# A change to a kernel

A Trainium2 kernel in raw Bass. Each change is traced through the code before it is run; then its result is given, and at the end why.

## The inputs

From the reference program:

~~~python
D_MODEL = 1024
BATCH = 1
SEQ = 512
DEPTH = 1
CHUNK = 64
N_MEM = 256
HEAD_DIM = 64
D_MIX = D_MODEL
FOX_HEADS = D_MIX // 2 // HEAD_DIM
CHK_HEADS = D_MIX // 2 // HEAD_DIM
D_FOX = FOX_HEADS * HEAD_DIM
D_CHK = CHK_HEADS * HEAD_DIM
LEFT_CHUNKS = 8
BAND = (LEFT_CHUNKS + 1) * CHUNK
MAX_REL = 128
N_REL = 2 * MAX_REL + 1
Q_BLOCK = 128
MEM_HEADS = 4
MEM_HEAD_DIM = D_MODEL // MEM_HEADS
D_FF = 4 * D_MODEL
EPS = 1e-6
D_IN = 3 * D_FOX + FOX_HEADS + 3 * D_CHK
DEPTH_2 = 2
N_MIXERS = 2
CONV_WIDTH = 31
HGRN_HEADS = 8
HGRN_DK = D_MODEL // HGRN_HEADS
HGRN_DV = D_MODEL // HGRN_HEADS
FORGET_DIM = HGRN_HEADS * HGRN_DK
D_FF_2 = 4 * D_MODEL
N_CONV_LAYERS = (DEPTH_2 + 1) // 2
N_HGRN_LAYERS = DEPTH_2 // 2
_drawn_inputs = setup_inputs
def setup_inputs(seed=0):
    out = dict(first_inputs(seed))
    for name, value in second_inputs(seed + 1).items():
        if name != "x":
            out[name + "_2"] = value
    return out
def setup_inputs(seed=0):
    import zlib
    import numpy as np
    out = dict(_drawn_inputs(seed))
    spreads = {}
    factors = {'norm1_g_2': 6.932,
     'norm2_g_2': 3.176,
     'ada_b_2': 4.649,
     'conv_dw_b_2': 25.792,
     'conv_ln_g_2': 8.0,
     'conv_ln_b_2': 45.76,
     'hgrn_lb_logits_2': 8.0,
     'hgrn_gn_g_2': 8.0}
    for name, (base, spread) in spreads.items():
        noise = np.random.default_rng([zlib.crc32(name.encode()), seed]).standard_normal(out[name].shape)
        drawn = base * np.exp(spread * noise) if base else spread * noise
        out[name] = __import__('jax').numpy.asarray(drawn.astype(out[name].dtype))
    for name, factor in factors.items():
        out[name] = (out[name] * factor).astype(out[name].dtype)
    return out
~~~

## The kernel

This version passes the check below. Parts that the changes do not touch are left out, as marked.

~~~python
import itertools
from contextlib import ExitStack
import numpy as np
import concourse.bass as bass
from concourse import mybir
F = mybir.dt.float32
FR = mybir.dt.float32r
U32 = mybir.dt.uint32
ALU = mybir.AluOpType
ACT = mybir.ActivationFunctionType
AX = mybir.AxisListType
ADD, MUL, SUB, MAX, MIN = ALU.add, ALU.mult, ALU.subtract, ALU.max, ALU.min
T = 512
KB = 8
# ... lines 15 to 29 left out
for _name, _w in [("mix_pre", 8), ("bf", 1), ("eps", 1), ("mix_out", 8), ("mix_post", 8), ("mem_kv", 8), ("mem_pre", 8), ("mem_post", 8),
                  ("ff_pre", 8), ("ff_post", 8), ("n1", 16), ("n2", 16), ("ada_b", 96), ("dw", 8 * TAPS),
# ... lines 32 to 40 left out
    def up(self, *key, by=1):
        self.value += by
        self.of[key] = self.value
        return self.sem, by
    def at(self, *key):
        return self.sem, self.of[key] if self.counted else 0
# ... lines 47 to 49 left out
    def wait_ge(self, sem, value):
        if self.e is not None and self.met.get(id(sem), 0) < value:
            self.met[id(sem)] = value
            self.e.wait_ge(sem, value)
# ... lines 54 to 56 left out
    def wait_ge(self, sem, value):
        return self
# ... lines 59 to 63 left out
    def put(self, i, *events):
        self.free.append((i, events))
# ... lines 66 to 127 left out
class Schedule:
# ... lines 129 to 131 left out
        self.lin, self.obk, self.tmps = Slots(6), Slots(2), Slots(NTMP)
# ... lines 133 to 137 left out
    def do(self, kind, **kw):
        kw["kind"] = kind
        self.items.append(kw)
# ... lines 141 to 222 left out
    def seam(self, tag, name, k0, c0, src, ev, norm):
        n = self.take(name, k0, c0 + 128 * (KB - 2), 256)
        scale = norm["scale"](0)
        for half in range(2):
            for m in range(2):
# ... lines 228 to 230 left out
                for k in range(0, KB, 2):
                    self.do("lin", nc=256, src=src, half=half, split=False, parts=[p], ks=(k, k + 1))
                    yield 0.25
                    if half and m == 0 and k == 2:
                        norm["close"](0)
# ... lines 236 to 242 left out
                self.lin.put(b, *((*e, *cols(half)[1]) for e in ev(tag, j, b, half)))
                if half and m == 0:
                    next(scale)
                    next(scale)
        run(scale)
    def fresh_tm(self, tag, name, k0, c0, src, ev, between):
        n = self.take(name, k0, c0, 256, ahead=False)
        parts = []
        for i in range(4):
            b, after = self.lin.get()
            parts.append(dict(i=i, b=b, after=after, key=("lin", tag, i)))
        self.do("lin_tm", n=n, src=src, parts=parts[:2], ks=range(3), half=0)
        between()
        self.highs(n + NSPLIT)
        self.do("lin_tm", n=n, src=src, parts=parts[:2], ks=range(3, KB), half=0)
        self.do("lin_tm", n=n, src=src, parts=parts[2:], ks=range(KB), half=1)
        self.piece_done[n] = parts[-1]["key"]
        for p in parts:
            self.lin.put(p["b"], *ev(tag, p["i"], 0, p["b"], p["key"]))
    def linear_tm(self, tag, name, k0, c0, ncols, src, ev, width=T, keep=False):
        for c in range(0, ncols, 256):
            n = self.take(name, k0, c0 + c, 256, keep=keep)
            for i in range(width // 128):
                b, after = self.lin.get()
                parts = [dict(i=i, b=b, after=after, key=("lin", tag, c, i))]
                self.do("lin_tm", n=n, src=src, parts=parts, ks=range(4))
                yield 1.0
                if i == 1:
                    self.lows(1 if keep else 99)
                self.do("lin_tm", n=n, src=src, parts=parts, ks=range(4, KB))
                if i == width // 128 - 1:
                    self.piece_done[n] = parts[0]["key"]
                self.lin.put(b, *ev(tag, i, c, b, parts[0]["key"]))
                yield 1.0
    def square(self, tag, j, blk, after, last=False, by="pool", half=None):
        if last:
            s, free = self.tmps.get() if half != 1 else (self.tail[0], ())
            self.tail = (s, ("act", "sq", tag, j))
            self.do("square", tag=tag, j=j, blk=blk, s=s, after=after, free=free, add=None, half=half)
            return
        if self.nsq == 0:
            self.do("square", tag=tag, j=j, blk=blk, s=None, after=after, free=self.acc, add=None, half=None)
            self.acc = (("act", "sq", tag, j),)
        else:
            s, free = self.tmps.get() if half != 1 else (self.part[0], ())
            self.do("square", tag=tag, j=j, blk=blk, s=s, after=after, free=free, add=self.acc, by=by, half=half)
            self.to_add = dict(tag=tag, j=j, s=s, add=self.acc)
            if half == 0:
                self.part = (s, ((by, "acc", tag, j, 0),))
                return
            self.tmps.put(s, (by, "acc", tag, j))
            self.acc = ((by, "acc", tag, j),)
        self.nsq += 1
    def close(self, tag, size, busy=0, out=None):
        b, after = self.lin.get()
        total, tail, key = self.acc, self.tail, ("mm", "sum", tag)
        self.tail = None
        if tail is not None:
# ... lines 301 to 307 stand in the diff
            self.do("busy", tag=tag, n=busy, b=b, after=after)
            self.lin.put(b, ("mm", "busy", tag))
            self.acc = (("mm", "busy", tag),)
    def close_half(self, tag, size, half, out=None):
        b, after = self.lin.get()
        key, tail = ("mm", "sum", tag), self.tail
        self.do("close", tag=tag, size=size, b=b, after=after, total=self.acc if half else self.part[1], tail=tail, key=key,
                rstd_free=() if half else self.rstd_free, out=out, half=half)
        self.lin.put(b, ("act", "ln", tag) if half else ("act", "ln", tag, 0))
        if half:
            self.tail = None
            self.tmps.put(tail[0], key)
            self.acc, self.nsq = (key,), 0
    def softmax(self, us, add):
        for u in us:
            u["c"] = 4 * (self.ncol % 16)
            self.ncol += 1
        self.do("soft_max", us=us, add=add)
        yield
        self.do("soft_exp", us=us, add=add)
        yield
        self.do("soft_div", us=us, add=add)
    def pair(self, g, p, rows):
        blk, id_ = 4 * g + p, (g, p, rows[-1])
        if rows[0] == 0:
            self.ob[g, p] = self.obk.get()
        o, ofree = self.ob[g, p]
        heads = [[dict(g=g, h=2 * p + x, i=i, w=128 * (i + 1), c0=128 * (i * (i + 1) - rows[0] * (rows[0] + 1)) // 2,
                       pb=64 * x, id=(g, 2 * p + x, i), pid=id_, sc=self.chead[g, 2 * p + x]) for i in rows]
                 for x in range(2)]
        us = [u for both in zip(*heads) for u in both]
        wait = []
        for units in heads:
            b, free = self.lin.get()
            wait += free
            for u in units:
                u["b"] = b
        self.do("scores", us=us, blk=blk, id=id_, after=wait)
        for units in heads:
            slot, free = self.lslots.get()
            for u in units:
                u["l"], u["lfree"] = slot, free
                self.do("bias", u=u)
        yield
        steps = self.softmax(us, True)
        next(steps)
        for units in heads:
            self.lin.put(units[0]["b"], ("dve", "max", units[-1]["id"]))
        yield
        yield from steps
        yield
        for units in heads:
            b, free = self.lin.get()
            for u in units:
                u["b2"] = b
                self.do("turn", u=u, after=free if u is units[0] else ())
            self.lslots.put(units[0]["l"], ("mm", "turn", units[-1]["id"]))
        yield
        for x, units in enumerate(heads):
            slot, free = self.pslots.get()
            for u in units:
                u["p"] = slot
            self.do("turned", u=units[-1], pfree=free, w=sum(u["w"] for u in units))
            self.lin.put(units[0]["b2"], ("act" if x else "dve", "turned", units[-1]["id"]))
        yield
        self.do("values", us=us, g=g, o=o, id=id_, last=[units[-1] for units in heads], ofree=ofree if rows[0] == 0 else ())
        for units in heads:
            self.pslots.put(units[0]["p"], ("mm", "out", id_))
        if rows[-1] == 3:
            self.do("heads", blk=blk, o=o, id=id_)
# ... lines 378 to 383 stand in the diff
            self.chead[0, h] = 2 * (p % 2) + h % 2
            self.do("decay", h=h, sc=self.chead[0, h], n=p // 2 + 1,
                    cfree=(("pool", "bias", (0, h - 4, 3)),) if p > 1 else ())
    def rels(self, p):
        for h in (2 * p, 2 * p + 1):
            self.chead[1, h] = h % 2
            self.do("rel", h=h, sc=h % 2, after=(("dve", "max", (1, h - 2, 3)) if p else ("pool", "bias", (0, h + 4, 3)),))
    def pairs(self):
        self.do("rows")
        self.tmps.put(self.gate_slots[0], ("rows",))
        self.decays(0)
        for g in range(2):
            for p in range(4):
                if g == 0 and p < 3:
                    self.decays(p + 1)
                elif g == 0:
                    self.rels(0)
                else:
                    if p:
                        self.rels(p)
                    for h in (2 * p, 2 * p + 1):
                        self.do("rel_mask", h=h, sc=h % 2)
                for rows in ((0, 1), (2,), (3,)):
                    yield self.pair(g, p, rows)
    def post_pre(self, tag, nxt, src):
        self.close(tag, 1024, busy=BUSY)
        add = {}
        for j in range(KB):
            self.do("post", tag=tag, src=src, j=j, rb=None, z=None)
            if j:
                self.do("pre_lo", tag=tag, nxt=nxt, j=j - 1)
            self.do("post_x", tag=tag, src=src, j=j, pool=False, z=None)
            self.do("pre_hi", tag=tag, nxt=nxt, j=j)
            if j < 4:
                self.to_add = None
                self.square(nxt, j, ("xT", j), (self.x_event(tag, j),), by="dve")
                add[j + 2], self.to_add = self.to_add, None
            if add.get(j) is not None:
                self.do("add_square", **add[j])
        self.do("pre_lo", tag=tag, nxt=nxt, j=KB - 1)
        def rest():
            for j in range(4, KB):
                self.square(nxt, j, ("xT", j), (self.x_event(tag, j),))
        self.beside = rest
        self.rstd_free = (("dve", "post", tag, KB - 1),)
    def x_event(self, tag, j):
        pool = tag == "ff_post" and j in BY_POOL
        return ("pool" if pool else "dve", "x", tag, j)
    def join_part(self, j):
        for kind, key in (("cross", ("dve", "cross")), ("gsq", ("act", "gsq"))):
            s, free = self.tmps.get() if j else (None, ())
            self.do(kind, j=j, s=s, free=free)
            if j == KB - 1:
                self.tails[kind] = s
            elif j:
                self.tmps.put(s, ("dve" if kind == "cross" else "pool", kind + "_sum", j))
    def join(self):
# ... lines 441 to 445 left out
        self.lin.put(by, ("act", "ln", "ff_post"))
# ... lines 447 to 449 left out
        b, after = self.lin.get()
# ... lines 451 to 462 left out
        for j in range(KB):
            s, free = self.tmps.get()
            self.do("mod", tag="c1", j=j, s=s, half=None, after=(*free, self.x_event("ff_post", j)))
# ... lines 466 to 469 left out
            if j == 2:
                self.tmps.put(w, ("act", "ln", "c1"))
        self.lin.put(rb, ("dve", "post", "ff_post", KB - 1))
        self.rstd_free = (("dve", "mod", "c1", KB - 1),)
    def scale(self, tag, before, half):
        end = (0,) if half == 0 else ()
        held = None
        for j in range(KB):
            s, free = self.tmps.get()
            self.do("mod", tag=tag, j=j, s=s, half=half,
                    after=(*free, (*self.x_event(before, j), *(end if j >= KB - 2 else ()))))
# ... lines 481 to 489 left out
    def half_norm(self, tag, before):
# ... lines 491 to 493 left out
        return dict(close=lambda half: self.close_half(tag, 1024, half), scale=lambda half: self.scale(tag, before, half),
                    second=second)
    def ffn(self, tag, w1, r1, w2, r2, src, scaled, ev2, between=None, norm=None):
# ... lines 497 to 507 left out
        for q in range(4):
            yield from self.linear((tag, 1, q), w1, r1, 1024 * q, 1024, src, to_hidden(q),
                                   before=(lambda: self.close(tag, 1024)) if scaled and q == 0 else None,
# ... lines 511 to 515 left out
    def to_x(self, tag, gate, before, last, part=0):
        def ev(t, j, b, half=None):
            key = ("dve", "x", tag if last else (tag, part), j)
            self.do("resid", tag=tag, part=part, lin=t, gate=gate, j=j, b=b, half=half, key=key,
                    after=(self.x_event(before, j) if part == 0 else ("dve", "x", (tag, part - 1), j),))
# ... lines 521 to 524 left out
    def build(self):
        do = self.do
# ... lines 527 to 542 left out
        b, after = self.lin.get()
# ... lines 544 to 563 left out
        def close_first():
# ... lines 565 to 567 left out
            self.close("mix", 1024)
# ... lines 569 to 633 left out
        for j in range(KB):
            if j == 2:
                self.close("chk", 512)
# ... lines 637 to 660 left out
        queries = (self.linear("mq", "w_mq", 0, 0, 1024, ("h", "mem_pre"), to_mq,
                        before=lambda: self.close("mem_pre", 1024), fresh=4, hold=5))
# ... lines 663 to 691 left out
        outward = self.linear("w_mo", "w_mo", 0, 0, 1024, ("h", "mo"), to_block("mem_post"), fresh=2, step=1)
# ... lines 693 to 698 left out
        self.post_pre("mem_post", "ff_pre", "ymix")
# ... lines 700 to 733 left out
        run(weave(self.ffn("ff_pre", "w_ff1", 0, "w_ff2", 0, ("h", "ff_pre"), True, to_y), ada(CHUNKS[0]), RM, start=-12.0))
# ... lines 735 to 880 left out
        self.tmps.put(s2, ("act", "ln", "ln"))
        b, after = self.lin.get()
# ... lines 883 to 1035 left out
        for h in range(KB - 1):
            size = 12 + (8 if h in values_at else 4 * len(gates_at[h])) - (lead if h == 0 else 0)
            alongside(scan(h), self.paced(beside_scan(h)) if h else first, [size / sum(pace) * p for p in pace])
# ... lines 1039 to 1087 left out
        run(self.ffn("mlp2", "mlp1", 1024, "mlp2", 4096, ("h", "m2"), False, to_last, between=m2["second"],
                     norm=dict(close=close_final, scale=scale_final)))
        close_final(1)
        run(scale_final(1))
def build_program(nc, a):
    plan = Schedule()
    with ExitStack() as ctx:
# ... lines 1095 to 1111 left out
        s_mm = Flag(sem("s_psum_ready"))
        s_whi, s_wlo, s_wlo_pool = (Flag(sem(f"s_weight_{n}")) for n in ("high", "low", "low_by_pool"))
        s_hi, s_lo = Flag(sem("s_block_high")), Flag(sem("s_block_low"))
        s_act, s_dve, s_pool = Flag(sem("s_act_tile")), Flag(sem("s_dve_tile")), Flag(sem("s_pool_tile"))
# ... lines 1116 to 1132 left out
        banks = [ctx.enter_context(nc.psum_tensor(f"bank{i}", [128, T], F)) for i in range(8)]
# ... lines 1134 to 1144 left out
        with ExitStack() as st:
            st.enter_context(nc.sbuf_tensor("keep", [128, 26, T], F))
            mP = sb(st, "mP", [128, 2, 2, T])
        with ExitStack() as st:
# ... lines 1149 to 1152 left out
            xsq = sb(st, "xsq", [128, T])
# ... lines 1154 to 1189 left out
        def by_pool(n):
            name, k0, c0, nc_ = plan.pieces[n]
# ... lines 1192 to 1196 left out
        def piece(n):
            name, k0, c0, nc_ = plan.pieces[n]
# ... lines 1199 to 1205 left out
        def first_half(x):
            name, k0, c0, nc_ = plan.pieces[0]
# ... lines 1208 to 1210 left out
        GAIN = {"mem_pre": "mem_pre", "ff_pre": "ff_pre", "mix_post": "mix_post", "mem_post": "mem_post",
# ... lines 1212 to 1217 left out
        def copied(blk):
            return LANDED * sum(16 if direct(i) else 4 for i in range(blk % 2, blk + 1, 2))
# ... lines 1220 to 1228 left out
        def event(ev):
            if ev[0] == "x":
                return s_x[ev[1]], LANDED
            if ev[0] == "rows":
                return s_rows, LANDED
            return flags[ev[0]].at(*ev[1:])
# ... lines 1235 to 1249 left out
        def half(h, g, plane, c0, ln):
            return view(hX, 2048 * (h % 2) + 512 * plane + c0, [[2 * g, ln // (2 * g)], [g + 512, 2], [1, g]])
        def tensor_program(pe):
            mm = pe.e.matmul
            for it in plan.items:
                kind = it["kind"]
                for ev in it.get("after", ()) if kind in ("scores", "turn", "mscores", "mturn", "mvalues", "close",
# ... lines 1257 to 1318 left out
                elif kind == "close" and it["total"] is not None:
# ... lines 1320 to 1327 left out
                    m.then_inc(*s_mm.up("sum", it["tag"], *end))
# ... lines 1329 to 1512 left out
        def scalar_program(act):
# ... lines 1514 to 1518 left out
                    act.e.preload_act_table_set(name)
            tables(ROOT)
            for i in range(4):
                act.e.dma_start(xT[:, 2 * i:2 * i + 2, :], a["x"][:, 2 * i:2 * i + 2, :]).then_inc(s_x[i], LANDED)
                if i == 0:
                    act.e.dma_start(*first_half(1)).then_inc(s_first[1], LANDED)
            for it in plan.items:
                kind = it["kind"]
                if kind == "weight_hi":
                    n = it["n"]
                    if n >= len(plan.pieces):
                        continue
                    r, s, w = piece(n)
                    act.wait_ge(*landed(n))
                    if n >= NSPLIT:
                        act.wait_ge(*s_mm.at(*plan.piece_done[n - NSPLIT]))
                    for x, c in enumerate((slice(0, w // 2), slice(w // 2, w))):
                        do(wH[:, s, c], raw[:, r, c], ACT.Copy).then_inc(*s_whi.up(n, x))
                elif kind == "first_hi":
                    q = it["q"]
                    c = slice(512 * q, 512 * q + 512)
                    act.wait_ge(s_first[q // 2], LANDED)
                    do(wH[:, 0, c], raw[:, 0, c], ACT.Copy).then_inc(*s_whi.up(0, q))
                elif kind == "split0":
                    j = it["j"]
                    act.wait_ge(s_x[j // 2], LANDED)
                    act.wait_ge(s_vec0, LANDED)
                    do(hH[:, j, :], xT[:, j, :], ACT.Copy, scale=vc("mix_pre", j)).then_inc(*s_hi.up("mix", j))
                elif kind == "square":
                    for ev in it["free"]:
                        act.wait_ge(*event(ev))
                    out = nacc[:] if it["s"] is None else tmp[:, it["s"], :]
                    c, end = cols(it["half"])
                    for ev in it["after"]:
                        act.wait_ge(*event((*ev, *end)))
                    do(out[:, c], block(*it["blk"])[:, c], ACT.Square).then_inc(*s_act.up("sq", it["tag"], it["j"], *end))
                elif kind == "close_rows":
                    out = small[:, 224:228]
                    act.wait_ge(*s_mm.at("rows", it["tag"]))
                    act.wait_ge(s_vec0, LANDED)
                    do(out, banks[it["b"]][:, 0:4], ACT.Ln, bias=vc("eps", 0), scale=1.0 / 1024).then_inc(
                        *s_act.up("rows", it["tag"]))
                    act.wait_ge(*s_act.at("rows", it["tag"]))
                    do(out, out, ACT.Exp, scale=-0.5).then_inc(*s_act.up("row_rstd", it["tag"]))
                elif kind == "close":
                    r = rstd[:]
                    if it["tag"] == "fox":
                        r = yr[:]
                        act.wait_ge(*s_pool.at("bias", (0, 7, 3)))
                    else:
                        for ev in it["rstd_free"]:
                            act.wait_ge(*event(ev))
                    root = banks[it["out"][0]][:] if it["out"] else r
                    for ev in it["out"][1] if it["out"] else ():
                        act.wait_ge(*event(ev))
                    c, end = cols(it["half"])
                    act.wait_ge(*event((*it["key"], *end)))
                    do(r[:, c], banks[it["b"]][:, c], ACT.Ln, bias=vc("eps", 0), scale=1.0 / it["size"]).then_inc(
# ... lines 1577 to 1585 stand in the diff
                elif kind == "out" and it["by"] == "act":
                    store(act, it)
                elif kind == "out_gain":
                    j = it["j"]
                    act.wait_ge(*s_act.at("sq", "m2x", j))
                    do(xT[:, j, :], xT[:, j, :], ACT.Copy, scale=vc("final", j)).then_inc(*s_act.up("out_gain", j))
                elif kind == "gsq":
                    j = it["j"]
                    for ev in it["free"]:
                        act.wait_ge(*event(ev))
                    act.wait_ge(*s_dve.at("y", 3, j))
                    if j == 0:
                        act.wait_ge(*s_dve.at("ada", CHUNKS[0][-1], KB - 1, 1))
                    do(tmp[:, it["s"], :] if j else qsum, yff[:, j, :], ACT.Square, scale=vc("ff_post", j)).then_inc(
                        *s_act.up("gsq", j))
                elif kind == "join":
                    for ev in it["rstd_free"]:
                        act.wait_ge(*event(ev))
                    act.wait_ge(*s_mm.at("join", "y"))
                    do(rstd[:], banks[it["by"]][:], ACT.Ln, bias=vc("eps", 0), scale=1.0 / 1024).then_inc(
                        *s_act.up("ln", "ff_post"))
                    for ev in it["root_free"]:
                        act.wait_ge(*event(ev))
                    for ev in it["sum_free"]:
                        act.wait_ge(*event(ev))
                    act.wait_ge(*s_act.at("ln", "ff_post"))
                    do(tmp[:, it["w"], :], rstd[:], ACT.Exp, scale=-0.5).then_inc(*s_act.up("root", "ff_post"))
                    do(banks[it["rb"]][:], rstd[:], ACT.Exp, scale=-0.5).then_inc(*s_act.up("rstd", "ff_post"))
                    act.wait_ge(*s_act.at("rstd", "ff_post"))
                    act.wait_ge(*s_dve.at("join", 4))
                    do(rstd[:], tmp[:, it["w"], :], ACT.Ln, bias=vc("eps", 0), scale=1.0 / 1024).then_inc(
                        *s_act.up("ln", "c1"))
                    act.wait_ge(*s_act.at("ln", "c1"))
                    do(rstd[:], rstd[:], ACT.Exp, scale=-0.5).then_inc(*s_act.up("rstd", "c1"))
                elif kind == "ev_v":
                    g, i, c = it["g"], it["i"], it["c"]
                    act.wait_ge(*s_mm.at(*it["lin"]))
                    act.wait_ge(*s_act.at("row_rstd", "mix"))
                    do(vt[:, g, i, c:c + 256], banks[it["b"]][:, 0:256], ACT.Copy, scale=small[:, 224 + i:225 + i]).then_inc(
                        *s_act.up("v", g, i, c))
                elif kind == "ev_gate":
                    z, e = tmp[0:8, it["s1"], :], tmp[0:8, it["s2"], :]
                    for ev in it["after"]:
                        act.wait_ge(*event(ev))
                    act.wait_ge(*s_dve.at("gate", 2))
                    do(e, z, ACT.Abs).then_inc(*s_act.up("gate", 1))
                    act.wait_ge(*s_act.at("gate", 1))
                    do(e, e, ACT.Exp, scale=-1.0).then_inc(*s_act.up("gate", 2))
                    act.wait_ge(*s_act.at("gate", 2))
                    do(e, e, ACT.Ln, bias=1.0).then_inc(*s_act.up("gate", 3))
                elif kind == "soft_exp":
                    for u in it["us"]:
                        c = u["c"]
                        nm, rs = small[:, c + 1:c + 2], small[:, c + 2:c + 3]
                        c0 = u.get("c0", 0)
                        L = Lb[:, u["l"], c0:c0 + u["w"]]
                        act.wait_ge(*s_dve.at("neg", u["id"]))
                        do(L, L if it["add"] else banks[u["b"]][:, 0:u["w"]], ACT.Exp, bias=nm, accum_out=rs).then_inc(
                            *s_act.up("exp", u["id"]))
                elif kind == "turned":
                    u = it["u"]
                    if u["pb"]:
# ... lines 1648 to 1650 left out
                        do(PTb[:, u["p"], 0:it["w"]], banks[u["b2"]][:, 0:it["w"]], ACT.Copy).then_inc(
# ... lines 1652 to 1659 left out
                elif kind == "mem_split":
# ... lines 1661 to 1665 left out
                    do(hH[:, j, 0:256], blk, ACT.Copy, scale=vc("mem_kv", j)).then_inc(*s_hi.up("mem", j))
# ... lines 1667 to 1671 left out
                elif kind == "ev_mv":
# ... lines 1673 to 1676 left out
                    do(mvv[:, i, c:c + 256], banks[it["b"]][:, 0:256], ACT.Copy, scale=mr[:, 256 + i:257 + i]).then_inc(
                        *s_act.up("mv", i, c))
                elif kind == "mix_norm":
# ... lines 1680 to 1682 left out
                    do(hH[:, j, :], tmp[:, it["s"], :], ACT.Copy).then_inc(*s_hi.up("y", j))
                elif kind == "ev_block":
# ... lines 1685 to 1687 left out
                    do(ymix[j], banks[it["b"]][:], ACT.Copy).then_inc(*s_act.up("y", tag, j))
                elif kind == "pre_hi":
                    j = it["j"]
                    act.wait_ge(*event(plan.x_event(it["tag"], j)))
                    do(hH[:, j, :], xT[:, j, :], ACT.Copy, scale=vc(GAIN[it["nxt"]], j)).then_inc(*s_hi.up(it["nxt"], j))
                elif kind == "mturned":
# ... lines 1694 to 1698 left out
                    do(mP[:, u["p"], :, 128 * i:128 * i + 128], banks[u["b2"]][:, 0:256].rearrange("p (j t) -> p j t", j=2),
                       ACT.Copy).then_inc(*s_act.up("turned", u["id"]))
                elif kind == "mvalues":
# ... lines 1702 to 1704 left out
                    do(hH[:, blk, :], banks[6 + it["o"]][:], ACT.Copy).then_inc(*s_hi.up("mo", blk))
                elif kind == "hidden":
# ... lines 1707 to 1719 left out
                    elif tag == "ff_pre":
                        act.wait_ge(*event(plan.x_event("mem_post", KB - 1)))
                        act.wait_ge(*event(plan.x_event("mem_post", 0)))
# ... lines 1723 to 1725 left out
                    do(hidH[:, j, :], r, ACT.Copy).then_inc(*s_hi.up(tag, q, j))
                elif kind == "ev_y" and it["q"] == 0:
                    j = it["j"]
                    act.wait_ge(*s_mm.at("lin", it["lin"], j))
                    do(yff[:, j, :], banks[it["b"]][:], ACT.Copy).then_inc(*s_act.up("y", 0, j))
# ... lines 1731 to 1735 left out
                elif kind == "ada_sum":
# ... lines 1737 to 1740 left out
                    do(arow[:], banks[it["b"]][:], ACT.Copy).then_inc(*s_act.up("arow", ch))
# ... lines 1742 to 1780 left out
                elif kind == "ln_mean":
# ... lines 1782 to 1784 left out
                    do(tmp[:, it["s"], :], banks[it["b"]][:], ACT.Copy, scale=1.0 / (128 * EARLY)).then_inc(*s_act.up("mu"))
# ... lines 1786 to 1794 left out
                elif kind == "ln_root":
# ... lines 1796 to 1798 left out
                    do(rstd[:], tmp[:, it["s2"], :], ACT.Ln, bias=vc("eps", 0)).then_inc(*s_act.up("ln", "ln"))
                    act.wait_ge(*s_act.at("ln", "ln"))
                    do(rstd[:], rstd[:], ACT.Exp, scale=-0.5).then_inc(*s_act.up("rstd", "ln"))
                    tables(SILU)
                elif kind == "ln_out":
# ... lines 1804 to 1808 left out
                    do(hH[:, j, :], y, ACT.Copy).then_inc(*s_hi.up("c2", j))
# ... lines 1810 to 1817 left out
                elif kind == "ev_hv":
                    i, c = it["i"], it["c"]
                    act.wait_ge(*s_mm.at(*it["lin"]))
                    act.wait_ge(*event(plan.x_event("m1x", KB - 1)))
                    do(hv[:, i, c:c + 256], banks[it["b"]][:, 0:256], ACT.Copy).then_inc(*s_act.up("hv", i, c))
# ... lines 1823 to 1828 left out
                elif kind == "sig_z":
# ... lines 1830 to 1832 left out
                    if h < 2:
                        act.wait_ge(*event(plan.x_event("m1x", KB - 1)))
# ... lines 1835 to 1840 left out
                elif kind == "gather":
# ... lines 1842 to 1849 left out
                    do(tmp[:, it["s"], :].rearrange("p (n u j) -> p n u j", u=2, j=g), half(h, g, 0, 0, T),
                       ACT.Copy).then_inc(*s_act.up("gather", h, g))
                elif kind == "diag":
# ... lines 1853 to 1855 left out
                    act.wait_ge(*event(plan.x_event("m1x", KB - 1)))
                    act.wait_ge(*s_mm.at("diag", h))
                    do(hC[:, h % 2, :], banks[it["b"]][:, 0:256], ACT.Copy).then_inc(*s_act.up("put", h))
                elif kind == "spread":
# ... lines 1860 to 1864 left out
                    for c in range(2):
                        do(view(hS, 512 * x + 64 * c, [[128, 4], [1, 64]], 64 * c, 64),
                           hC[64 * c:64 * c + 64, x, :].rearrange("p (i t) -> p i t", i=4), ACT.Copy).then_inc(
                            *s_act.up("spread", h, c))
                elif kind == "off":
# ... lines 1870 to 1873 left out
                    act.wait_ge(*event(plan.x_event("m1x", KB - 1)))
                    act.wait_ge(*s_mm.at("level", h, lev))
                    for c in range(2):
                        do(view(hS, 512 * x + 64 - 64 * c, [[128, 4], [1, 64]], 64 * c, 64),
                           bank[64 * c:64 * c + 64, 0:256].rearrange("p (i t) -> p i t", i=4), ACT.Copy).then_inc(
                            *s_act.up("off", h, lev, c))
                elif kind == "turn_keys":
# ... lines 1881 to 1884 left out
                    do(hK[:, h % 2, d, :], banks[it["b"]][:, 0:384], ACT.Copy).then_inc(*s_act.up("turned_keys", h, d))
                elif kind == "states":
# ... lines 1887 to 1890 left out
                    do(hR[:, h % 2, d, 0:128], banks[it["b"]][:, 0:128], ACT.Copy).then_inc(*s_act.up("state", h, d, 0))
                elif kind == "hsq":
                    h = it["h"]
                    act.wait_ge(*event(plan.x_event("m1x", KB - 1)))
# ... lines 1895 to 1911 left out
                elif kind == "ho_split":
# ... lines 1913 to 1916 left out
                    do(hH[:, j, :], ho[:, j, :], ACT.Copy).then_inc(*s_hi.up("ho", j))
                    if j == KB - 2:
                        tables(ROOT)
        def vector_program(dve):
            e = dve.e
            for it in plan.items:
                kind = it["kind"]
                if kind == "weight_lo":
                    n = it["n"]
                    if n >= len(plan.pieces) or by_pool(n):
# ... lines 1927 to 1999 left out
                                dve.wait_ge(*s_pool.at("rel", u["h"]))
                                add = cneg[:, u["sc"], 384 - 128 * u["i"]:512]
                            e.tensor_tensor_reduce(L, ps, add, 1.0, -3.0e38, ADD, MAX, mx).then_inc(
                                *s_dve.up("max", u["id"]))
                        else:
                            e.tensor_reduce(mx, ps, AX.X, MAX).then_inc(*s_dve.up("max", u["id"]))
                    for u in it["us"]:
                        mx, nm = small[:, u["c"]:u["c"] + 1], small[:, u["c"] + 1:u["c"] + 2]
                        dve.wait_ge(*s_dve.at("max", u["id"]))
                        e.tensor_scalar(nm, mx, -1.0, None, MUL).then_inc(*s_dve.up("neg", u["id"]))
                elif kind == "soft_div":
                    for u in it["us"]:
                        rs, rr = small[:, u["c"] + 2:u["c"] + 3], small[:, u["c"] + 3:u["c"] + 4]
                        dve.wait_ge(*s_act.at("exp", u["id"]))
                        e.reciprocal(rr, rs).then_inc(*s_dve.up("rec", u["id"]))
                    for u in it["us"]:
                        c0 = u.get("c0", 0)
                        rr, L = small[:, u["c"] + 3:u["c"] + 4], Lb[:, u["l"], c0:c0 + u["w"]]
                        dve.wait_ge(*s_dve.at("rec", u["id"]))
                        e.tensor_scalar(L, L, rr, None, MUL).then_inc(*s_dve.up("div", u["id"]))
                elif kind == "turned":
                    u = it["u"]
                    if u["pb"] == 0:
                        for ev in it["pfree"]:
                            dve.wait_ge(*event(ev))
                        dve.wait_ge(*s_mm.at("turn", u["id"]))
                        e.tensor_copy(PTb[:, u["p"], 0:it["w"]], banks[u["b2"]][:, 0:it["w"]]).then_inc(
                            *s_dve.up("turned", u["id"]))
                elif kind == "heads":
                    dve.wait_ge(*s_mm.at("out", it["id"]))
                    e.tensor_copy(qk[:, it["blk"], :], banks[6 + it["o"]][:]).then_inc(*s_dve.up("y", it["blk"]))
                elif kind == "mem_split":
                    j = it["j"]
                    dve.wait_ge(s_mem[j // 2], LANDED)
                    dve.wait_ge(s_vec, LANDED)
                    dve.wait_ge(*s_hi.at("mem", j))
                    e.scalar_tensor_tensor(out=hL[:, j, 0:256], in0=memx[j // 2][:, j % 2, :], scalar=vc("mem_kv", j),
                                           in1=hH[:, j, 0:256].bitcast(F), op0=MUL, op1=SUB).then_inc(*s_lo.up("mem", j))
                elif kind == "ev_mk":
                    j = it["j"]
                    dve.wait_ge(*s_mm.at("lin", it["lin"], j))
                    dve.wait_ge(*s_act.at("mr"))
                    dve.wait_ge(*s_lo.at("mem", 7))
                    dve.wait_ge(*s_pool.at("macc", 7))
                    e.tensor_tensor(mkv[:, j, :], banks[it["b"]][:, 0:256], mr[:, 0:256], MUL).then_inc(*s_dve.up("mk", j))
                elif kind == "mix_norm":
                    j = it["j"]
                    for ev in it["after"]:
                        dve.wait_ge(*event(ev))
                    if j < 4:
                        dve.wait_ge(*s_act.at("rstd", "fox"))
                    else:
                        dve.wait_ge(*s_act.at("rstd", "chk"))
                    dve.wait_ge(*s_dve.at("y", j))
                    e.scalar_tensor_tensor(out=tmp[:, it["s"], :], in0=qk[:, j, :], scalar=vc("mix_out", j),
                                           in1=yr[:] if j < 4 else rstd[:], op0=MUL, op1=MUL).then_inc(
                        *s_dve.up("ynorm", j))
                elif kind == "mix_lo":
# ... lines 2058 to 2063 stand in the diff
                        dve.wait_ge(*event(ev))
                    dve.wait_ge(*s_dve.at("y", 3, j))
                    dve.wait_ge(*event(plan.x_event("mem_post", j)))
                    if j == 0:
                        dve.wait_ge(*s_dve.at("ada", CHUNKS[0][-1], KB - 1, 1))
                    out = tmp[:, it["s"], :] if j else psum
                    e.scalar_tensor_tensor(out=out, in0=yff[:, j, :], scalar=vc("ff_post", j), in1=xT[:, j, :],
                                           op0=MUL, op1=MUL).then_inc(*s_dve.up("cross", j))
                    if 0 < j < KB - 1:
                        dve.wait_ge(*s_dve.at("cross", j))
                        e.tensor_tensor(psum, psum, out, ADD).then_inc(*s_dve.up("cross_sum", j))
                elif kind == "join":
                    w, root = tmp[:, it["w"], :], banks[it["rb"]][:]
                    dve.wait_ge(*s_act.at("root", "ff_post"))
                    dve.wait_ge(*s_mm.at("join", "q"))
                    e.tensor_tensor(w, banks[it["bq"]][:], w, MUL).then_inc(*s_dve.up("join", 0))
                    dve.wait_ge(*s_mm.at("join", "p"))
                    dve.wait_ge(*s_dve.at("join", 0))
                    e.scalar_tensor_tensor(out=w, in0=banks[it["bp"]][:], scalar=2.0, in1=w, op0=MUL, op1=ADD).then_inc(
                        *s_dve.up("join", 1))
                    dve.wait_ge(*s_act.at("rstd", "ff_post"))
# ... lines 2085 to 2091 stand in the diff
                elif kind == "post":
                    tag, j = it["tag"], it["j"]
                    y = block(it["src"], j)
                    dve.wait_ge(*s_act.at("rstd", tag))
                    dve.wait_ge(*(s_dve.at("y", 3, j) if tag == "ff_post" else s_act.at("y", tag, j)))
                    for ev in it.get("after", ()):
                        dve.wait_ge(*event(ev))
                    e.scalar_tensor_tensor(out=y if it["z"] is None else banks[it["z"]][:], in0=y, scalar=vc(GAIN[tag], j),
                                           in1=rstd[:] if it["rb"] is None else banks[it["rb"]][:], op0=MUL,
                                           op1=MUL).then_inc(*s_dve.up("post", tag, j))
                elif kind == "post_x" and not it["pool"]:
                    tag, j = it["tag"], it["j"]
                    dve.wait_ge(*s_dve.at("post", tag, j))
                    if tag == "mix_post":
                        dve.wait_ge(s_x[j // 2], LANDED)
                    else:
                        dve.wait_ge(*event(plan.x_event("mem_post" if tag == "ff_post" else "mix_post", j)))
                    z = block(it["src"], j) if it["z"] is None else banks[it["z"]][:]
                    e.tensor_tensor(xT[:, j, :], xT[:, j, :], z, ADD).then_inc(*s_dve.up("x", tag, j))
                elif kind == "add_square":
                    dve.wait_ge(*s_act.at("sq", it["tag"], it["j"]))
                    for ev in it["add"]:
                        dve.wait_ge(*event(ev))
                    e.tensor_tensor(nacc[:], nacc[:], tmp[:, it["s"], :], ADD).then_inc(*s_dve.up("acc", it["tag"], it["j"]))
                elif kind == "pre_lo":
                    j = it["j"]
                    dve.wait_ge(*s_hi.at(it["nxt"], j))
                    dve.wait_ge(*event(plan.x_event(it["tag"], j)))
                    e.scalar_tensor_tensor(out=hL[:, j, :], in0=xT[:, j, :], scalar=vc(GAIN[it["nxt"]], j),
                                           in1=hH[:, j, :].bitcast(F), op0=MUL, op1=SUB).then_inc(*s_lo.up(it["nxt"], j))
                elif kind == "ev_mq":
                    j = it["j"]
                    dve.wait_ge(*s_mm.at("lin", it["lin"], j))
                    dve.wait_ge(*s_act.at("rstd", "mem_pre"))
                    e.scalar_tensor_tensor(out=mq[j], in0=banks[it["b"]][:], scalar=0.0625, in1=rstd[:],
                                           op0=MUL, op1=MUL).then_inc(*s_dve.up("mq", j))
                elif kind == "mvalues":
                    blk = 2 * it["h"] + it["d"]
                    dve.wait_ge(*s_hi.at("mo", blk))
                    e.tensor_tensor(hL[:, blk, :], banks[6 + it["o"]][:], hH[:, blk, :].bitcast(F), SUB).then_inc(
                        *s_lo.up("mo", blk))
                elif kind == "hidden":
                    tag, q, j, r = it["tag"], it["q"], it["j"], tmp[:, it["s"], :]
                    if it["scaled"]:
                        for ev in it["after"]:
                            dve.wait_ge(*event(ev))
                        dve.wait_ge(*s_mm.at("lin", it["lin"], j))
                        dve.wait_ge(*s_act.at("rstd", tag))
                        e.scalar_tensor_tensor(out=r, in0=banks[it["b"]][:], scalar=0.0, in1=rstd[:], op0=MAX,
                                               op1=MUL).then_inc(*s_dve.up("relu", tag, q, j))
                    else:
                        dve.wait_ge(*s_act.at("relu", tag, q, j))
                        e.tensor_tensor(r, r, r, MUL).then_inc(*s_dve.up("hsq", tag, q, j))
                elif kind == "hidden_lo":
                    tag, q, j, r = it["tag"], it["q"], it["j"], tmp[:, it["s"], :]
                    dve.wait_ge(*s_hi.at(tag, q, j))
                    e.tensor_tensor(hidL[:, j, :], r, hidH[:, j, :].bitcast(F), SUB).then_inc(*s_lo.up(tag, q, j))
                elif kind == "ev_y" and it["q"]:
# ... lines 2150 to 2153 left out
                elif kind == "ada":
# ... lines 2155 to 2157 left out
                    if k == 0:
# ... lines 2159 to 2161 left out
                        else:
                            dve.wait_ge(*event(plan.x_event("mem_post", KB - 1)))
# ... lines 2164 to 2207 left out
                elif kind == "ev_u":
# ... lines 2209 to 2211 left out
                    dve.wait_ge(*event(plan.x_event("ff_post", KB - 1)))
                    dve.wait_ge(*event(plan.x_event("ff_post", KB - 2)))
# ... lines 2214 to 2255 left out
                elif kind == "ln_out":
                    j = it["j"]
                    y = yc[:, j, :]
                    dve.wait_ge(*s_act.at("rstd", "ln"))
# ... lines 2260 to 2353 left out
                elif kind == "hnorm":
                    h = it["h"]
                    dve.wait_ge(*s_act.at("hr", h))
                    dve.wait_ge(*event(plan.x_event("m1x", KB - 1)))
# ... lines 2358 to 2368 left out
                elif kind == "out" and it["j"] >= OUT_POOL:
# ... lines 2370 to 2372 left out
                    dve.wait_ge(*event((*plan.x_event("m2x", j), *(end if j >= KB - 2 else ()))))
                    e.scalar_tensor_tensor(out=xT[:, j, c], in0=xT[:, j, c], scalar=vc("final", j), in1=banks[it["rb"]][:, c],
                                           op0=MUL, op1=MUL).then_inc(*s_dve.up("out", j, *end))
        def pool_program(pool):
            e = pool.e
            e.memset(rstd[:], 0.0).then_inc(*s_pool.up("clear"))
            for it in plan.items:
                kind = it["kind"]
                if kind == "weight_lo":
                    n = it["n"]
                    if n >= len(plan.pieces) or not by_pool(n):
# ... lines 2384 to 2427 left out
                elif kind == "post_x" and it["pool"]:
# ... lines 2429 to 2433 left out
                    else:
                        pool.wait_ge(*event(plan.x_event("mem_post" if tag == "ff_post" else "mix_post", j)))
# ... lines 2436 to 2442 left out
                elif kind == "pads":
                    pool.wait_ge(*event(plan.x_event("ff_post", KB - 1)))
                    pool.wait_ge(*event(plan.x_event("ff_post", KB - 2)))
# ... lines 2446 to 2476 left out
        def sync_program(sp):
            dma = sp.e.dma_start
            def fetch(n):
                name, k0, c0, nc_ = plan.pieces[n]
# ... lines 2481 to 2493 left out
            for it in plan.items:
                kind = it["kind"]
                if kind == "weight_hi" and 1 < it["n"] < len(plan.pieces) - 1:
                    fetch(it["n"] + 1)
                elif kind == "rows":
                    sp.wait_ge(*s_dve.at("gate", 6))
                    dma(a["rows"], tmp[0:8, plan.gate_slots[0], :]).then_inc(s_rows, LANDED)
# ... lines 2501 to 2515 left out
                elif kind == "ada_load":
# ... lines 2517 to 2519 left out
                    if n < 2:
                        sp.wait_ge(*event(plan.x_event("mem_post", KB - 1)))
# ... lines 2522 to 2526 left out
                elif kind == "pads":
                    sp.wait_ge(*event(plan.x_event("ff_post", KB - 1)))
                    sp.wait_ge(*event(plan.x_event("ff_post", KB - 2)))
# ... lines 2530 to 2538 left out
                elif kind == "masks":
                    sp.wait_ge(*event(plan.x_event("m1x", KB - 1)))
# ... lines 2541 to 2621 left out
~~~

## The check

Each version is built for the chip and then run in the instruction-level simulator with its race detector on. The run must end, and the outputs must be finite and agree with the reference within bounds. A version can fail by a data race, a semaphore race, a deadlock, NaN or inf, wrong values, a read of memory that it has not written, or a refusal by the build. The simulator fills memory that was never written with NaN and refuses most reads of bytes that still belong to an earlier tile.

## Change 1, to the kernel above

~~~diff
--- before.py
+++ after.py
@@ -301,7 +301,7 @@
             self.tmps.put(tail[0], key)
         self.do("close", tag=tag, size=size, b=b, after=after, total=total, tail=tail, key=key, rstd_free=self.rstd_free,
                 out=out, half=None)
-        self.lin.put(b, ("act", "xsq" if tag == "ff_pre" else "ln", tag))
+        self.lin.put(b, ("act", "ln", tag), *((("dve", "xsq", tag),) if tag == "ff_pre" else ()))
         self.acc, self.nsq = (key,), 0
         if busy:
             b, after = self.lin.get()
@@ -378,6 +378,7 @@
             self.obk.put(o, ("dve", "y", blk))
             self.square("fox" if g == 0 else "chk", p, ("qk", blk), (("dve", "y", blk),), last=p == 3)
             if g == 0 and p == 3:
+                yield
                 self.close("fox", 512)
     def decays(self, p):
         for h in (2 * p, 2 * p + 1):
@@ -1577,9 +1578,6 @@
                         *s_act.up("ln", it["tag"], *end))
                     act.wait_ge(*s_act.at("ln", it["tag"], *end))
                     do(root[:, c], r[:, c], ACT.Exp, scale=-0.5).then_inc(*s_act.up("rstd", it["tag"], *end))
-                    if it["tag"] == "ff_pre":
-                        act.wait_ge(*event(plan.x_event("mem_post", KB - 1)))
-                        do(xsq[:], banks[it["b"]][:], ACT.Copy).then_inc(*s_act.up("xsq", it["tag"]))
                     if it["tag"] == "final":
                         act.wait_ge(*s_act.at("rstd", "final", *end))
                         do(r[:, c], r[:, c], ACT.Exp, scale=-0.5).then_inc(*s_act.up("rstd_sb", "final", *end))
@@ -2058,6 +2056,10 @@
                     j = it["j"]
                     dve.wait_ge(*s_hi.at("y", j))
                     e.tensor_tensor(hL[:, j, :], tmp[:, it["s"], :], hH[:, j, :].bitcast(F), SUB).then_inc(*s_lo.up("y", j))
+                elif kind == "close" and it["tag"] == "ff_pre":
+                    dve.wait_ge(*event(plan.x_event("mem_post", KB - 1)))
+                    dve.wait_ge(*s_mm.at("sum", it["tag"]))
+                    e.tensor_copy(xsq[:], banks[it["b"]][:]).then_inc(*s_dve.up("xsq", it["tag"]))
                 elif kind == "cross":
                     j = it["j"]
                     for ev in it["free"]:
@@ -2085,7 +2087,7 @@
                     dve.wait_ge(*s_dve.at("join", 1))
                     e.tensor_tensor(w, root, w, MUL).then_inc(*s_dve.up("join", 2))
                     dve.wait_ge(*s_dve.at("join", 2))
-                    dve.wait_ge(*s_act.at("xsq", "ff_pre"))
+                    dve.wait_ge(*s_dve.at("xsq", "ff_pre"))
                     e.tensor_tensor(w, w, xsq[:], ADD).then_inc(*s_dve.up("join", 3))
                     dve.wait_ge(*s_dve.at("join", 3))
                     e.tensor_scalar(w, w, 0.0, None, MAX).then_inc(*s_dve.up("join", 4))
~~~

### Trace

1. The hunks, in order.
- Hunk 1, `Schedule.close`: for tag `ff_pre`, bank `b` returns to `self.lin` on `("act","ln",tag)` plus `("dve","xsq",tag)` instead of `("act","xsq",tag)`. Other tags keep `("act","ln",tag)`.
- Hunk 2, `pair`: one extra `yield` before `self.close("fox", 512)` at g=0, p=3. It touches emission order, `self.acc`, `self.tail`, `self.nsq`, `lin` and `tmps`.
- Hunk 3, `scalar_program`: removes the wait on `x_event("mem_post", 7)`, the copy of `banks[b]` into `xsq`, and the `s_act` increment `xsq`.
- Hunk 4, `vector_program`: adds a DVE `tensor_copy(xsq[:], banks[it["b"]][:])` after waits on `x_event("mem_post", 7)` and `s_mm` `("sum","ff_pre")`, incrementing `s_dve`.
- Hunk 5, DVE `join`: waits on `s_dve` `xsq` instead of `s_act` `xsq`.

2. Are the new operands legal? `banks[b]` is `[128, 512]` fp32, 2 KiB per partition, one whole bank. `xsq` is `[128, T]` in SBUF. DVE reads PSUM, and there is only one PSUM input. The build has nothing to refuse here.

3. Is the bank written before DVE reads it? The tensor program ends `close` with `m.then_inc(*s_mm.up("sum", it["tag"], *end))`. `close` passes `half=None`. The event `("act","ln",tag)` carries no suffix, so `end` is empty there. The DVE wait `s_mm.at("sum","ff_pre")` therefore names the matmul's own increment, and the read follows the write.

4. Who else reads that bank at that time? The ScalarE `close` branch runs `act.wait_ge(*event((*it["key"], *end)))` with `key = ("mm","sum",tag)`. It then runs `do(r[:, c], banks[it["b"]][:, c], ACT.Ln, ...)` over all 128 partitions and 512 columns. Before that it waits only on `rstd_free`, which `post_pre` set to `("dve","post","mem_post",7)`. That event is an earlier DVE instruction, issued before `x` of block 7.

5. Does anything order the DVE copy against the Ln? In the passing version both reads ran on ScalarE: Ln, a wait on `ln`, Exp, then the copy. No second engine read the bank.
- DVE after ScalarE: the new branch waits on `("dve","x","mem_post",7)` and `("mm","sum","ff_pre")`. Neither is an `s_act` event. Earlier DVE waits concern items placed before this `close` in `plan.items`, while `ln` for `ff_pre` is incremented inside this item. The first printed DVE wait on it is in `hidden`, `s_act.at("rstd", tag)`, which comes later in the queue than the copy because `close` is the `before` of the q=0 linear.
- ScalarE after DVE: the branch holds no wait on `s_dve` `xsq`.
- With N as the `s_mm` value of the sum, both engines are released when `s_mm` reaches N, and both read partitions 0 to 127 of bank `b`.

6. Is a read beside a read a conflict? The Trainium skill, page "PSUM — Partial Sum Buffer", states that two engines on one bank and quadrant at once raise `PSUM_COLLISION`. It includes a ScalarE read with a VectorE read, and says colliding readers mostly get wrong data. All four quadrants overlap here. The missing edge is a property of the waits, so it is present on every schedule.

7. Bank release, hunk 1. The next matmul into `b` waits for both `ln` and the DVE `xsq`, which covers both readers against the writer. `event` resolves `("dve","xsq","ff_pre")` through `flags["dve"]`, and hunk 4 creates that key. No printed line still names `("act","xsq")`. This release orders TensorE only, not the two readers with each other.

8. Deadlock? The DVE copy waits on the sum matmul, which needs the squares and `pool` accumulations of items emitted before `close`. The later matmul waits on the copy, an earlier item. These waits point backwards in `plan.items` or to the same `close` item, so they form no cycle.

9. The write to `xsq` and its reader. `xsq` may overlay earlier tensors. The removed wait on `x_event("mem_post", 7)` is carried over to DVE unchanged. The allocation lines 1149 to 1152 are left out. In `join`, the same-engine read of `xsq` is guarded by `s_dve.at("xsq","ff_pre")`, and that pair is ordered.

10. Hunk 2. After `square("fox", 3, ..., last=True)` sets `self.tail`, `close("fox")` is now one step late. Could a `chk` square touch `acc` or `nsq` in between? The first comes at pair (1, 0, rows (3,)), three generators later, at the end of its steps. The tail's `tmps` slot stays held until `close` puts it back. The ScalarE wait on `("pool","bias",(0,7,3))` refers to an earlier item. The driver that interleaves the generators is left out.

11. Weighing. The build accepts the code, no wait cycle shows, and hunk 2 shows no fault in the printed lines. The fault that stands is the unordered ScalarE Ln and DVE copy on the same PSUM bank at the `ff_pre` close. The forecast is a PSUM bank conflict reported by the race detector at that point.

Verdict before the run: it fails with a data race (chance of passing: 13 in 100).

### Result

The version failed with a data race.

~~~text
PsumBankConflict: PSUM bank conflict (core 0): Activation READ(bank3) and the earlier DVE READ(bank3) both use PSUM bank 3, partitions 0-31, and nothing orders them: the earlier instruction is DVE instruction #628 and engine Activation is only synchronized with DVE instructions through #623.
Prior Instruction I-2376 : DVE TensorCopy wait:S[s_psum_ready]>=242 out=[dt.float32@xsq_set:[[512, 128], [1, 512]]] in=[dt.float32@bank3_set:[[512, 128], [1, 512]]]  update:S[s_dve_tile]++1
Current Instruction I-5989 : ACT Activation wait:S[s_psum_ready]>=242 out=[dt.float32@rstd_set:[[512, 128], [1, 512]]] in=[dt.float32@bank3_set:[[512, 128], [1, 512]], dt.float32@vec_set+9:[[506, 128], [1, 1]], 0.0009765625, 0] func=ActivationFunctionType.Ln  update:S[s_act_tile]++1
~~~

## Trying a fix

Step 5 found this fault: its N is 242 on `s_psum_ready`, its bank is bank 3. I-2376, the DVE copy, is DVE instruction #628; the `Ln`, I-5989, sits on an engine synchronized only through #623. The copy needs a wait on that `Ln`.

~~~diff
--- before.py
+++ after.py
@@ -2060,4 +2060,5 @@
                     dve.wait_ge(*event(plan.x_event("mem_post", KB - 1)))
                     dve.wait_ge(*s_mm.at("sum", it["tag"]))
+                    dve.wait_ge(*s_act.at("ln", it["tag"]))
                     e.tensor_copy(xsq[:], banks[it["b"]][:]).then_inc(*s_dve.up("xsq", it["tag"]))
                 elif kind == "cross":
~~~

The copy now starts only after `Ln` has finished reading bank 3, and the release already waits for both readers. `Ln` itself waits for the sum and for earlier DVE work, never for this copy, so no cycle appears. The remaining risk is a fault behind the first one: a late use of `xsq`, or the postponed fox close changing a value. Neither shows in the printed lines, so a pass is likely. Chance of passing: 88 in 100.

The patched version passed the check.

The run confirms that the added wait closes the conflict, with the extra `yield` in place; hunk 2 was not tested alone, and the patched version was not run on a chip. The patch cures the fault. It gives up the overlap of the copy with the `Ln`, which the bank could not allow. The copy's earlier wait on the sum is now redundant, since the `Ln` waits for the same event. A wait of the `Ln` on the copy would also order the two reads; that version was not run.

## Why change 1 failed

The rule comes from the Trainium skill, page "PSUM — Partial Sum Buffer": two engines may not use one bank and quadrant at once, reads against reads included. Before the change both reads were ScalarE instructions in one queue, with a wait on the `Ln` between them.

A run on a chip could give wrong results (not run): by that page, overlapping reads mostly return wrong data, here into `rstd` or `xsq`.

The trace in hindsight. The forecast before the first run was right, in kind and in place. Steps 4, 5 and 6 decided it, and they hold. Step 3 inferred an empty `end` although `cols` is left out; the message agrees, with one wait value for both readers. Step 9 rested on left-out allocation lines, although `xsq = sb(st, "xsq", [128, T])` is itself printed, and step 10 on the left-out generator driver. The patched version keeps the DVE write to `xsq` and the extra `yield` and passes, which settles both doubts for this check only.

To carry over. When a PSUM access moves to another engine, list the other engines' accesses to that bank and quadrant, reads and writes alike, and look for a chain of waits that orders each pair. Waiting on the same matmul does not order two readers.
